# A change to a kernel

A Trainium2 kernel in raw Bass. Each change is traced through the code before it is run; then its result is given, and at the end why.

## The inputs

From the reference program:

~~~python
D_MODEL = 1024
BATCH = 1
SEQ = 512
DEPTH = 2
N_EVEN = (DEPTH + 1) // 2
N_ODD = DEPTH // 2
GLA_HEADS = 4
GLA_DK = 64
GLA_DV = 128
GLA_GATE_RANK = 16
GLA_GATE_TAU = 16.0
GLA_CHUNK = 64
DSA_HEADS = 4
DSA_HEAD_DIM = 128
IDX_HEADS = 8
IDX_DIM = 64
DSA_TOPK = 256
POOL_WINDOWS = (2, 4, 8, 16)
POOL_GROUPS = 4
POOL_CH = 128
SB_HEADS = 4
SB_HEAD_DIM = 128
BLOCK_Q = 128
ROPE_THETA = 10000.0
NORM_EPS = 1e-6
D_FF = ((8 * D_MODEL + 3 * 256 - 1) // (3 * 256)) * 256
AB_SPLITS = (GLA_HEADS * GLA_DK, GLA_HEADS * GLA_DK, GLA_HEADS * GLA_DV, GLA_GATE_RANK,
             GLA_HEADS * GLA_DV,
             DSA_HEADS * DSA_HEAD_DIM, DSA_HEADS * DSA_HEAD_DIM, DSA_HEADS * DSA_HEAD_DIM,
             IDX_HEADS * IDX_DIM, IDX_DIM, IDX_HEADS)
AB_IN = sum(AB_SPLITS)
D_MIX_AB = GLA_HEADS * GLA_DV + DSA_HEADS * DSA_HEAD_DIM
CD_SPLITS = (POOL_GROUPS * POOL_CH, SB_HEADS * SB_HEAD_DIM, SB_HEADS * SB_HEAD_DIM,
             SB_HEADS * SB_HEAD_DIM)
def setup_inputs(seed=0):
    out = dict(first_inputs(seed))
    for name, value in second_inputs(seed + 1).items():
        if name != "x":
            out[name + "_2"] = value
    for name, value in third_inputs(seed + 2).items():
        if name != "x":
            out[name + "_3"] = value
    return out
def setup_inputs(seed=0):
    import zlib
    import numpy as np
    out = dict(_drawn_inputs(seed))
    spreads = {}
    factors = {'gla_gate_b': 8.0,
     'dsa_q_norm': 3.217,
     'dsa_k_norm': 3.867,
     'ctx_3': 8.0,
     'c_ctx_3': 8.0,
     'b_mod_3': 8.0,
     'g_pre_mix_3': 7.602,
     'g_post_mix_3': 7.729,
     'g_pre_mlp_3': 7.663,
     'g_post_mlp_3': 8.0,
     'ret_decay_logit_3': 8.0,
     'sgu_w_s_3': 3.231,
     'sgu_b_s_3': 8.0,
     'sgu_norm_3': 8.0,
     'w_branch_a_3': 3.412,
     'w_branch_b_3': 3.709}
    for name, (base, spread) in spreads.items():
        noise = np.random.default_rng([zlib.crc32(name.encode()), seed]).standard_normal(out[name].shape)
        drawn = base * np.exp(spread * noise) if base else spread * noise
        out[name] = __import__('jax').numpy.asarray(drawn.astype(out[name].dtype))
    for name, factor in factors.items():
        out[name] = (out[name] * factor).astype(out[name].dtype)
    return out
~~~

## The kernel

This version passes the check below. Parts that the changes do not touch are left out, as marked.

~~~python
from contextlib import ExitStack, contextmanager
import numpy as np
import concourse.bass as bass
from concourse import mybir
F32 = mybir.dt.float32
F32R = mybir.dt.float32r
I32 = mybir.dt.int32
ALU = mybir.AluOpType
ACT = mybir.ActivationFunctionType
AX = mybir.AxisListType
P = 128
S = 512
D = 1024
KD = D // P
# ... lines 15 to 24 left out
RING = 4
SLOT = 8 * P
ADA_RING = 4
POOL = 58
SPLIT_RING = 2
ACT_ROWS = 8
TRIG = (12, 13, 10, 11)
FIRST_ROWS = (0, 2, 4, 6, 8, 14, 16, 18, 20, 22, 24, 26, 28, 34, 36, 38)
# ... lines 33 to 83 left out
def late_constants():
# ... lines 85 to 89 left out
    cols = np.tile(np.arange(64, dtype=np.float32), S // 64)
# ... lines 91 to 105 left out
VECTORS = [
    ("mix_norm", 2 * D), ("ffn_norm", 2 * D), ("ada_b", 2 * 6 * D), ("gla_gate_b", 256), ("gla_out_norm", P),
    ("dsa_q_norm", P), ("dsa_k_norm", P), ("pool_scale", 4 * P), ("sb_q_norm", P), ("sb_k_norm", P),
    ("norm_mix_2", 2 * D), ("norm_ffn_2", 2 * D), ("norm_final_2", D), ("m_conv_w_2", 4 * D), ("m_conv_b_2", D),
    ("m_head_norm_2", D), ("c_b_in_2", 2 * D), ("c_dw_w_2", CONV * D), ("c_dw_b_2", D), ("c_ln_g_2", D),
    ("c_ln_b_2", D), ("c_b_out_2", D), ("f_conv_w_2", 2 * 3 * 2 * FF), ("f_conv_b_2", 2 * 2 * FF),
    ("b_mod_3", 6 * D), ("g_pre_mix_3", D), ("g_post_mix_3", D), ("g_pre_mlp_3", D), ("g_post_mlp_3", D),
# ... lines 113 to 118 left out
STAGES = [
    ("iq", "feat", 4, 8), ("ik", "feat", 1, 8), ("dv", "tok", 4, 8), ("gv", "tok", 4, 8), ("gq", "feat", 2, 8),
# ... lines 121 to 132 left out
STAGE = {s[0]: s for s in STAGES}
# ... lines 134 to 148 left out
def projection_keys():
    keys = []
    for name, kind, tiles, _ in STAGES:
        keys += [(name, t) for t in range(tiles)]
        if name == "ik":
            keys += [("iw", t) for t in range(NB)] + [("glow", 0)]
        if name == "mqk":
# ... lines 156 to 162 stand in the diff
    for t in range(1, 10):
        k += [("stat_d", t - 1)] if t <= 8 else []
        k += [("rot_d", t - 2)] if t >= 2 else []
    k += [("kdt", t) for t in range(2)] + [("att", h) for h in range(4)]
# ... lines 167 to 172 left out
    k += [("ss", 1), ("bc", 1), ("ss", 2), ("bc", 2)]
    k += [("stat_s", t) for t in range(8)] + [("z", 0, j) for j in range(NB)]
    for slot in range(SB_SLOTS):
# ... lines 176 to 180 left out
    k += [("ss", 3), ("bc", 3), ("ss", 4), ("bc", 4)]
    k += [("acol", 0)]
    for slot in range(10):
# ... lines 184 to 190 left out
    k += [("ss", 5), ("bc", 5), ("ss", 6), ("bc", 6), ("ssc", 0), *(("dw", t) for t in range(KD)), ("lnm", 0), ("lnv", 0), ("ss", 7), ("bc", 7)]
    k += [("ss", 8), ("ss", 9), ("bc", 9), ("bc", 8)]
# ... lines 193 to 200 left out
    k += [("ht", half, b) for half in range(2) for b in range(4)]
# ... lines 202 to 230 left out
        self.banks, self.full_sem, self.empty_sem = banks, full, empty
# ... lines 232 to 238 left out
    def filled(self, key):
        return self.full_sem, self.number[key] + 1
    def emptied(self, key):
        n = self.number[key]
        return self.empty_sem[n % RING], n // RING + 1
class Chip:
    def __init__(self, nc, ctx, dram):
        self.dram = dram
        def sb(name, shape, dt=F32):
            return ctx.enter_context(nc.sbuf_tensor(name, shape, dt))
        def sem(name):
            return ctx.enter_context(nc.semaphore(name))
# ... lines 251 to 254 left out
        with ExitStack() as rows:
            self.ada = rows.enter_context(nc.sbuf_tensor("ada_ring", [P, (ADA_RING - 1) * D], F32))
            self.cond = rows.enter_context(nc.sbuf_tensor("cond", [P, 2 * D], F32))
        self.late_r = sb("late_rounded", [P, (ADA_RING + 1) * D], F32R)
        self.sq_const = sb("squares", [P, len(SQUARES) * P])
        self.other = sb("others", [P, sum(v.shape[1] for v in other_constants().values())])
        self.vec = sb("vectors", [P, NV])
# ... lines 262 to 265 left out
        self.mod = sb("mod", [P, 4 * 48])
        self.gain = sb("gain", [P, 9 * 8])
        self.acc = sb("ada_acc", [P, 8])
        self.small = sb("small", [P, 208])
# ... lines 270 to 278 left out
        with ExitStack() as mlstm:
            mlstm.enter_context(nc.sbuf_tensor("below_m_lo", [P, (KD + 36) * S], F32))
# ... lines 281 to 287 left out
        self.sgu_w = self.cond[:, 3 * S:4 * S]
        self.sgu_b = self.cond[:, 2 * S:3 * S]
        banks = [ctx.enter_context(nc.psum_tensor(n, [P, RING, S], F32)) for n in ("proj_banks", "mix_banks")]
        self.proj = Ring(banks[0], sem("proj_full"), [sem(f"proj_empty{i}") for i in range(RING)], projection_keys())
        self.mix = Ring(banks[1], sem("mix_full"), [sem(f"mix_empty{i}") for i in range(RING)], mixing_keys())
        self.landed = [sem(f"w_landed{i}") for i in range(RING)]
        self.first_rows = [sem(f"first_row{i}") for i in range(len(FIRST_ROWS))]
        self.ada_landed = [sem(f"ada_landed{i}") for i in range(ADA_RING)]
# ... lines 296 to 302 stand in the diff
            "p_head", "hm_ready", "hsq_ready", "den_abs", "u_ready", "u_centred", "u_sq", "u_normed", "u_act",
            "x_ready", "r_normed", "ctx_sq", "ctx_scaled", "hc_ready", "final_sq", "final_summed", "final_sum", "vs_var", "vs_std", "vs_ready", "lg_abs", "lg_ready", "table_arg", "table_ready",
            "pr_ready", "sgu_ready", "branch_hi", "branch_lo", "merged", "relu_ready", "mlp_raw", "mlp_hi", "mlp_mid", "grow_diag", "y_sq", "y_root", "x_new", "h10_root", "h10_diag", "h10_hi", "h10_raw", "h10_lo", "out_ready", "out_stored",
        )}
        self.first_chunk, n = {}, 0
        self.first_split, m = {}, 0
        for s in STAGES:
            self.first_chunk[s[0]] = n
# ... lines 311 to 314 left out
    def T(self, i, n=1):
        return self.pool[:, i * S:(i + n) * S]
    def X(self, k):
        return self.x[:, k * S:(k + 1) * S]
    def H(self, k):
        return self.h[:, k * S:(k + 1) * S]
    def ada_slot(self, row):
        q = row % ADA_RING
        if q < ADA_RING - 1:
            return self.ada[:, q * D:(q + 1) * D]
        return self.cond[:, D:2 * D] if row < 80 else self.T(56, 2)
    def ada_has_landed(self, row):
        return self.ada_landed[row % ADA_RING], 16 * (row // ADA_RING + 1)
    def last_mid(self, n, raw=None, rows=None):
        raw, rows = raw or self.relu_raw, rows or self.ada
# ... lines 330 to 334 left out
    def late_tile(self, i):
        src = self.ada if i < 4 else self.cond
        return src[:, (i % 4) * S:(i % 4 + 1) * S]
# ... lines 338 to 359 left out
    def ctx(self, k):
        return self.ada[:, k * CTX:(k + 1) * CTX]
    def q_scale(self, h):
        return self.small[:, 192 + NB * h:192 + NB * (h + 1)]
# ... lines 364 to 405 left out
    def x_scale(self, t):
        return self.small[:, 196 + t:197 + t]
    def y_bias(self, t, n=1):
        return self.small[:, 200 + t:200 + t + n]
    def x_bias(self, t):
        return self.small[:, 204 + t:205 + t]
# ... lines 412 to 424 left out
    def const(self, name):
        at = 0
        for k, v in other_constants().items():
            if k == name:
                return self.other[:, at:at + v.shape[1]]
            at += v.shape[1]
        raise KeyError(name)
    def v(self, name, k=0, n=1):
        return self.vec[:, VCOL[name] + k:VCOL[name] + k + n]
    def m(self, layer, part, k=0, n=1):
        at = 48 * layer + 8 * part + k
        return self.mod[:, at:at + n]
    def g(self, use, k=0, n=1):
        return self.gain[:, 8 * use + k:8 * use + k + n]
    def slot(self, chunk):
        i = chunk % RING
        return self.w[:, i * SLOT:(i + 1) * SLOT]
# ... lines 442 to 449 left out
    def link(self, ins):
        self.done(ins, self.chain)
    def done(self, ins, sem):
        ins.then_inc(sem, 1)
        self.eng.wait_ge(sem, self.next(sem))
# ... lines 455 to 459 left out
MODULATED = {0: (0, 0, 0, 1), 1: (1, 0, 3, 2), 2: (2, 1, 0, 3), 3: (3, 1, 3, 4), 9: (4, 2, 0, 6), 10: (5, 2, 3, 7)}
NORM_OF = {stage: r for r, stage in NORM_AFTER.items()}
PLAIN = {4: ("norm_mix_2", 0), 5: ("norm_ffn_2", 0), 6: ("norm_mix_2", 8), 7: ("norm_ffn_2", 8)}
PLAIN_SPLIT = (4, 5, 7)
SQ0, RSTD = 44, 54
def stat_count(norm):
    return norm if norm < 9 else norm - 1
def h_count(norm, k):
# ... lines 468 to 478 stand in the diff
    for stage in STAGES:
        name, kind, tiles, kt = stage
        first, total = c.first_chunk[name], chunks_of(stage)
        if kt == FT:
            split = c.first_split[name]
            with sp.Fori(0, 2) as i:
                for q in range(12):
                    sp.wait_ge(s["w_split"], i * 12 + (split + q - RING + 1))
                    w = pieces(kt)[q % 3] * P
                    src = d["w_" + name][bass.ds(i * 4 + q // 3, 1)].rearrange("o p f -> p (o f)")[:, (q % 3) * SLOT:(q % 3) * SLOT + w]
                    sp.dma_start(c.slot(first + q)[:, 0:w], src).then_inc(c.landed[(first + q) % RING], 16)
            continue
        looped = kind in ("loop", "branch")
# ... lines 492 to 499 stand in the diff
            use0 = proj.number[(name, 0)]
            with sp.Fori(1, total // RING) as i:
                for q in range(RING):
                    if name in SPLIT:
                        sp.wait_ge(s["w_split"], RING * (i - 1) + (c.first_split[name] + q + 1))
                    else:
                        sp.wait_ge(proj.full_sem, use0 + (RING // per) * (i - 1) + q // per + 1)
                    sp.dma_start(c.slot(first + q), d["w_" + name][bass.ds(i * RING + q, 1)].rearrange("o p f -> p (o f)")) \
                        .then_inc(c.landed[(first + q) % RING], 16)
    for t in range(NB):
        for p in range(2):
            sp.wait_ge(s["out_ready"], 2 * t + p + 1)
            sp.dma_start(d["out"][t * P:(t + 1) * P, p * S:(p + 1) * S], c.late_tile(4 * p + t)).then_inc(s["out_stored"], 16)
    sp.wait_ge(s["out_stored"], 16 * KD)
def chunk_use(c, chunk):
    name = [s[0] for s in STAGES if c.first_chunk[s[0]] <= chunk][-1]
    if name in SPLIT:
        return c.sem["w_split"], c.first_split[name] + chunk - c.first_chunk[name] + 1
    _, kind, tiles, kt = STAGE[name]
    n = chunk - c.first_chunk[name]
# ... lines 520 to 525 left out
def gpsimd_program(nc, pool, c):
    d, s = c.dram, c.sem
    row = lambda ap: ap.partition_broadcast(P)
    pool.dma_start(c.cond[:, 0:D], row(d["c"])).then_inc(s["c_loaded"], 16)
    for dst, src in (
        (c.T(31).bitcast(I32), row(d["positions"])),
        (c.wsmall[:, :], d["w_small"]), (c.gate_up[:, :], d["gla_gate_up"]), (c.m_bias[:, :], d["m_bias"]),
    ):
        pool.dma_start(dst, src).then_inc(s["setup"], 16)
    def modulation(first, count):
        dram = first + len(FIRST_ROWS)
        for q in range(ADA_RING):
            if first > 0:
                pool.wait_ge(s["ada_used"], first + q - ADA_RING + 1)
            pool.dma_start(c.ada_slot(first + q), d["ada"][dram + q]).then_inc(c.ada_landed[q], 16)
        with pool.Fori(1, count // ADA_RING) as i:
            for q in range(ADA_RING):
# ... lines 543 to 550 stand in the diff
    ):
        pool.dma_start(dst, src).then_inc(s["late"], 16)
    pool.wait_ge(s["gla_ready"], 2)
    modulation(32, 48)
    pool.wait_ge(*c.proj.filled(("up0", 2 * FT - 1)))
    pool.dma_start(c.pool_w, d["pool_w"]).then_inc(s["pool_loaded"], 16)
    pool.wait_ge(s["ada_used"], 80)
    pool.dma_start(c.cond[:, 0:D], row(d["c_3"])).then_inc(s["cond_loaded"], 16)
    pool.dma_start(c.cond[:, D:2 * D], row(d["c_ctx_3"])).then_inc(s["cond_loaded"], 16)
    modulation(80, 48)
    pool.wait_ge(s["m_lo_ready"], KD)
    pool.dma_start(c.ada[:, 0:KD * CTX].rearrange("p (k t) -> p k t", k=KD), d["ctx"].rearrange("(k p) t -> p k t", p=P)).then_inc(s["ctx_loaded"], 16)
    pool.wait_ge(*c.proj.filled(("dn2", 7)))
    for t in range(KD):
        for n, k in enumerate(range(CONV - PE_TAPS[t], CONV)):
# ... lines 566 to 569 left out
    pool.wait_ge(*c.mix.filled(("ss", 9)))
# ... lines 571 to 581 left out
def tensor_program(nc, pe, c):
    s, proj, mix, T, H, X = c.sem, c.proj, c.mix, c.T, c.H, c.X
    mm = nc.tensor.matmul
    def open_bank(ring, key):
        pe.wait_ge(*ring.may_fill(key))
        return ring.bank(key)
    def feature_tile(name, t, rhs, n=S, ready=None):
        bank = open_bank(proj, (name, t))
        per = pieces(STAGE[name][3])
        k = 0
        for q, size in enumerate(per):
            chunk = c.first_chunk[name] + t * len(per) + q
            pe.wait_ge(*c.chunk_landed(chunk))
            for i in range(size):
                if ready is not None:
                    pe.wait_ge(*ready(k))
                last = mm(bank[:, 0:n], c.slot(chunk)[:, i * P:(i + 1) * P], rhs(k), start=k == 0, stop=k == sum(per) - 1)
                k += 1
        last.then_inc(proj.full_sem, 1)
    def first_pair(name, r, lo):
        split0 = c.first_split[name]
        keep_clock(open_bank(proj, (name, 0)))
        for k in range(KD):
            pe.wait_ge(s["h_rounded"], 8 * SPLIT_NORMS.index(r) + k + 1)
            w = slice(k * P, (k + 1) * P)
# ... lines 607 to 612 left out
        for t in range(2):
            for k in range(KD):
                pe.wait_ge(s["h_ready"], h_count(r, k))
                last = mm(proj.bank((name, t)), c.hi(split0 + t)[:, k * P:(k + 1) * P], lo(k), start=False, stop=k == KD - 1)
            last.then_inc(proj.full_sem, 1)
    def pair_step(name, k, hi, lo, first=0):
# ... lines 619 to 627 left out
    def split_loop(name, hi, lo, ready, norm=None, started=False):
# ... lines 629 to 631 left out
        def four_tiles(i, first=0):
            for j in range(first, 4):
# ... lines 634 to 636 left out
                for q, size in enumerate(per):
                    n = j * len(per) + q
                    pe.wait_ge(s["w_split"], i * (4 * len(per)) + (split0 + n + 1))
                    for b in range(size):
                        if j == 0 and ready is not None and ready(k) is not None:
                            pe.wait_ge(*ready(k))
# ... lines 643 to 658 left out
        bank, n = open_bank(proj, (name, t)), c.first_split[name] + t
# ... lines 660 to 683 left out
    def token_tiles(name, part, lhs, toks=4, between=None):
        for q in range(4):
            chunk = c.first_chunk[name] + 4 * part + q
# ... lines 687 to 697 left out
    def sum_squares(key, ready, tile, count, n=S, first=0, end=None):
        bank = open_bank(mix, key) if first == 0 else mix.bank(key)
        for k in range(first, end or count):
            pe.wait_ge(*ready(k))
            last = mm(bank[:, 0:n], c.square("ones"), tile(k), start=k == 0, stop=k == count - 1)
        if end is None:
# ... lines 704 to 710 left out
    def norm(r):
        n = stat_count(r)
        if r > 0:
            keep_clock(open_bank(mix, ("ss", r)))
# ... lines 715 to 723 left out
        if r > 0:
            keep_clock(open_bank(mix, ("bc", r)))
        pe.wait_ge(s["rstd_ready"], r + 1)
        spread_rows(r, 1)
    def row_sums(r, squares, first, last):
        bank = (open_bank(mix, ("ss", r)) if first else mix.bank(("ss", r)))[0:4, 0:P]
        for j in range(NB):
            ins = mm(bank, c.const("pick")[:, 4 * j:4 * j + 4], squares[:, j * P:(j + 1) * P], start=first and j == 0,
# ... lines 732 to 734 left out
    def spread_rows(r, at):
        bank = open_bank(mix, ("bc", r))
        for j in range(NB):
            last = mm(bank[:, j * P:(j + 1) * P], c.const("sel")[0:4, j * P:(j + 1) * P], T(RSTD)[0:4, at * P:(at + 1) * P], start=True, stop=True)
        last.then_inc(mix.full_sem, 1)
    def swap(key, name, src):
        mm(open_bank(mix, key), c.square(name), src, start=True, stop=True).then_inc(mix.full_sem, 1)
    def h_ready(r):
        return lambda k: (s["h_ready"], h_count(r, k))
    def h_tok(k, t):
        return c.h[:, k * S + t * P:k * S + (t + 1) * P]
# ... lines 746 to 757 stand in the diff
                bank = open_bank(proj, ("iw", n))
                for k in range(KD):
                    last = mm(bank[:, 0:8], h_tok(k, n), c.wsmall[:, 32 * k + 16:32 * k + 24], start=k == 0, stop=k == 7)
                last.then_inc(proj.full_sem, 1)
            bank = open_bank(proj, ("glow", 0))
            for k in range(KD):
                last = mm(bank[0:16, :], c.wsmall[:, 32 * k:32 * k + 16], H(k), start=k == 0, stop=k == 7)
            last.then_inc(proj.full_sem, 1)
    def value_half(n):
        q, half = n // 2, n % 2
        chunk = c.first_chunk["dv"] + q
        pe.wait_ge(*c.chunk_landed(chunk))
        for t in range(2 * half, 2 * half + 2):
# ... lines 771 to 775 left out
    pe.wait_ge(s["iq_ready"], 5)
# ... lines 777 to 790 left out
    for name in ("gq", "gk"):
        for t in range(STAGE[name][2]):
            feature_tile(name, t, H)
    def gla_transpose(t):
        if t == 0:
            pe.wait_ge(s["gla_ready"], 2)
        bank = open_bank(mix, ("kdt", t))
# ... lines 798 to 800 left out
    def gla_scores(h):
        bank, r = open_bank(mix, ("att", h)), 64 * (h % 2)
        for n in range(NB):
            w = slice(n * P, (n + 1) * P)
# ... lines 805 to 808 left out
        bank = open_bank(mix, ("kv", t, e))
# ... lines 810 to 819 left out
        bank = open_bank(mix, ("o", h))
# ... lines 821 to 830 left out
        bank = proj.bank(("gr", t)) if half else open_bank(proj, ("gr", t))
# ... lines 832 to 863 left out
    for t in range(10):
# ... lines 865 to 875 left out
        if 2 <= t <= 5:
            pe.wait_ge(s["head_normed"], t - 1)
# ... lines 878 to 891 left out
    pe.wait_ge(s["head_roped"], 8)
# ... lines 893 to 931 left out
    def stick_scores(h):
        pe.wait_ge(s["head_normed"], 4 + h + 1)
# ... lines 934 to 937 left out
    def stick_sums(h):
        pe.wait_ge(s["sp_ready"], h + 1)
        sp = T(34 + 3 * (h % 2), 3)
# ... lines 941 to 952 left out
        bank = open_bank(mix, ("sb", h))
# ... lines 954 to 963 left out
        if slot in SB_SCORES:
            stick_scores(SB_SCORES[slot])
        if slot in SB_SUMS:
            stick_sums(SB_SUMS[slot])
        if slot in SB_VALUES:
# ... lines 969 to 977 left out
        bank, squares = open_bank(mix, ("stat_s", t - 1)), T(20 + (t - 1) % 2)
# ... lines 979 to 1005 left out
        bank = open_bank(proj, key)
# ... lines 1007 to 1011 left out
    bank = open_bank(mix, ("acol", 0))
    for j in range(NB):
        last = nc.tensor.transpose(bank[:, 4 * j:4 * j + 4], T(29)[0:4, j * P:(j + 1) * P], c.square("ident")[0:4, 0:4])
# ... lines 1015 to 1072 left out
        bank = open_bank(mix, ("dw", t - 1))
# ... lines 1074 to 1106 left out
    for t in range(9):
        if t < 8:
            if t == 0:
                pe.wait_ge(s["h_ready"], h_count(9, KD - 1))
# ... lines 1111 to 1120 left out
    pe.wait_ge(s["head_roped"], 16)
# ... lines 1122 to 1148 left out
        bank = open_bank(mix, ("grow", n))
# ... lines 1150 to 1160 left out
        bank = open_bank(mix, ("four", t))
# ... lines 1162 to 1166 left out
        bank = open_bank(mix, ("sgu", t))
# ... lines 1168 to 1174 left out
    with pe.Fori(0, 4) as i:
        for j in range(12):
# ... lines 1177 to 1180 left out
            at, count = ((0, KD), (0, KD), (0, KD), (0, 4), (4, 2), (6, 2))[g]
# ... lines 1182 to 1190 left out
    def token_stage(name, hi, lo, held, ready=None):
        chunks, first = STAGE[name][3] // 2, c.first_split[name]
        def products(n, part, q, t, whole=None):
# ... lines 1194 to 1196 left out
            for i in range(2):
                k, w = 2 * q + i, slice(i * S, (i + 1) * S)
                if part == 0 and t == 0 and ready is not None and ready(k) is not None:
                    pe.wait_ge(*ready(k))
# ... lines 1201 to 1203 left out
        for part in range(2):
            for q in range(chunks if part == 0 else chunks - 2):
                n = chunks * part + q
                pe.wait_ge(s["w_split"], first + n + 1)
# ... lines 1208 to 1213 left out
        pe.wait_ge(s["w_split"], first + 2 * chunks)
# ... lines 1215 to 1220 left out
    def half_turned(half):
        pe.wait_ge(s["h10_diag"], 2 * half + 2)
        for b in range(4):
            bank = open_bank(mix, ("ht", half, b))
            for k in range(2 * b, 2 * b + 2):
                for t in range(2 * half, 2 * half + 2):
                    at = k % 2 * 256 + t % 2 * P
                    last = mm(bank[:, at:at + P], X(k)[:, t * P:(t + 1) * P], c.token_scale(t), start=True, stop=True)
            last.then_inc(mix.full_sem, 1)
    def half_pair(half):
        cols = slice(256 * half, 256 * (half + 1))
        for k in range(KD):
            pe.wait_ge(s["h10_hi"], KD * half + k + 1)
# ... lines 1234 to 1240 left out
        for k in range(KD):
            pe.wait_ge(s["h10_lo"], KD * half + k + 1)
            for t in range(2):
                last = mm(proj.bank(("upr", t))[:, cols], c.first_up(t)[0][:, k * P:(k + 1) * P], c.H_lo(k)[:, cols], start=False,
                          stop=k == KD - 1, skip_group_check=True)
                if half == 1 and k == KD - 1:
                    last.then_inc(proj.full_sem, 1)
    for half in range(2):
        half_turned(half)
        half_pair(half)
# ... lines 1251 to 1253 left out
TRI = (0, 512, 896, 1152, 1280)
RP = (24, 25, 26, 53, 54, 55)
MIXED_M = 12
def scalar_program(nc, act, c):
    s, proj, mix, T, H, X = c.sem, c.proj, c.mix, c.T, c.H, c.X
    st = Steps(act, s["act_chain"])
    def f(out, in_, func, **kw):
        return nc.scalar.activation(out, in_, func, **kw)
    def copy_out(ring, key, dst, func=ACT.Copy, rows=P, n=S, **kw):
        act.wait_ge(*ring.filled(key))
        st.last(f(dst, ring.bank(key)[0:rows, 0:n], func, **kw), ring.emptied(key))
    eps = c.const("eps")
    def root(key, dst, count, n=S):
        copy_out(mix, key, dst, ACT.Sqrt, n=n, scale=1.0 / count, bias=eps)
    def round_h(r, k):
        act.wait_ge(s["h_raw"], 8 * PLAIN_SPLIT.index(r) + k + 1)
        st.done(f(c.norm_hi(r, k), H(k), ACT.Copy), s["h_rounded"])
    def round_chunk(name, n):
        split, chunk = c.first_split[name] + n, c.first_chunk[name] + n
# ... lines 1273 to 1279 left out
    def round_ahead(name, i, j):
        split, chunk = c.first_split[name] + j + SPLIT_RING, c.first_chunk[name] + j + SPLIT_RING
        act.wait_ge(c.landed[chunk % RING], i * 16 + 16 * (chunk // RING + 1))
        st_round(f(c.hi(split), c.slot(chunk), ACT.Copy))
    def round_down(layer):
        for n in range(SPLIT_RING, 3 * KD):
# ... lines 1286 to 1292 left out
            if layer == 3 and n >= 3 * KD - KD:
                k = n - 3 * KD + KD
                act.wait_ge(s["ctx_scaled"], k + 1)
                st.done(f(c.ctx(k), c.ctx(k), ACT.Identity, scale=c.g(6, k), bias=c.m(3, 0, k)), s["hc_ready"])
# ... lines 1297 to 1301 left out
                round_chunk(name, k + SPLIT_RING)
            if k == KD - 1:
                prepare(NORM_OF[name])
            square(NORM_OF[name], k)
    def set_table(func):
# ... lines 1307 to 1313 stand in the diff
            act.wait_ge(s["x_ready"], KD + k + 1)
        st.done(f(T(SQ0 + k), X(k), ACT.Square), s["sq_ready"])
        if r == 8:
            st.done(f(H(k), X(k), ACT.Square, scale=c.v("norm_final_2", k)), s["final_sq"])
# ... lines 1318 to 1321 left out
    def norm(r):
# ... lines 1323 to 1325 left out
                    prepare(r)
                square(r, k)
        act.wait_ge(*mix.filled(("ss", r)))
        ins = f(T(RSTD)[0:4, 0:P], mix.bank(("ss", r))[0:4, 0:P], ACT.Sqrt, scale=1.0 / D, bias=eps[0:4, :])
# ... lines 1330 to 1336 stand in the diff
                round_h(r, k)
    def final_norms():
        act.wait_ge(s["final_sum"], 1)
        both = T(RSTD)[0:4, 2 * P:3 * P]
        f(both, both, ACT.Sqrt, scale=1.0 / D, bias=c.const("eps_squared")[0:4, :]).then_inc(s["final_sum"], 1)
        f(T(RSTD)[0:4, 0:P], mix.bank(("ss", 8))[0:4, 0:P], ACT.Sqrt, scale=1.0 / D, bias=eps[0:4, :]).then_inc(mix.emptied(("ss", 8))[0], 1)
        shift_and_round(9)
    def shift_and_round(r):
        use, layer, part, ready = MODULATED[r]
        act.wait_ge(s["mod_ready"], ready)
        for k in range(KD):
            act.wait_ge(s["xn_ready"], 8 * list(MODULATED).index(r) + k + 1)
            if r in SPLIT_NORMS:
                st.done(f(c.norm_hi(r, k), H(k), ACT.Identity, bias=c.m(layer, part, k)), s["h_rounded"])
            else:
                f(H(k), H(k), ACT.Identity, bias=c.m(layer, part, k)).then_inc(s["h_ready"], 1)
    def head_stat(ring, key, raw, sq, scale=1.0):
# ... lines 1354 to 1360 stand in the diff
    act.wait_ge(s["constants"], 16 * 2)
    norm(0)
# ... lines 1363 to 1372 stand in the diff
        copy_out(proj, ("iw", n), c.small[:, 8 + 8 * n:16 + 8 * n], n=8, scale=(8 ** -0.5) * (64 ** -0.5))
    copy_out(proj, ("glow", 0), T(53)[0:16, :], rows=16)
    n = 0
    for b in range(1, NB):
        for h in range(8):
            if n >= 2:
                act.wait_ge(s["idx_used"], n - 1)
            copy_out(mix, ("idx", b, h), T(20 + n % 2)[:, 0:P * (b + 1)], ACT.Relu, n=P * (b + 1))
            n += 1
    for t in range(4):
        copy_out(proj, ("dv", t), T(34 + t))
    for t in range(2):
        act.wait_ge(*mix.filled(("gate", t)))
        f(T(54 + t), mix.bank(("gate", t)), ACT.Identity, bias=c.v("gla_gate_b", t))
        st.last(f(T(56 + t), mix.bank(("gate", t)), ACT.Abs, bias=c.v("gla_gate_b", t)), mix.emptied(("gate", t)))
    st.link(f(T(56, 2), T(56, 2), ACT.Exp, scale=-1.0))
    st.done(f(T(56, 2), T(56, 2), ACT.Ln, bias=c.const("one")), s["gate_ready"])
    for t in range(4):
        copy_out(proj, ("gv", t), T(30 + t))
    for t in range(2):
        copy_out(proj, ("gq", t), T(26 + t), scale=64 ** -0.5)
    for t in range(2):
        copy_out(proj, ("gk", t), T(28 + t))
    for n in range(2, 4):
        trig(n)
    for t in range(2):
        act.wait_ge(s["span_ready"], t + 1)
# ... lines 1400 to 1403 left out
        last = T(56 + t).rearrange("p (n c) -> p n c", c=CHUNK)[:, :, CHUNK - 1:CHUNK]
        st.done(f(c.small[:, 40 + 8 * t:48 + 8 * t].unsqueeze(2), last, ACT.Exp, scale=1 / 16), s["decay_ready"])
    for t in range(9):
        if 2 <= t < 4:
            act.wait_ge(s["head_normed"], t - 1)
# ... lines 1409 to 1416 left out
    for t in range(2):
        copy_out(mix, ("kdt", t), T(14 + t))
# ... lines 1419 to 1421 left out
    def gla_evict(key):
# ... lines 1423 to 1425 left out
        if kind == "stat_o":
            copy_out(mix, ("stat_o", 0), T(52)[:, 0:P], ACT.Sqrt, n=P, scale=1.0 / P, bias=eps)
        if kind == "gr" and key[2] == 1:
            copy_out(proj, ("gr", t), T(22 + t))
# ... lines 1430 to 1476 left out
    for t in range(9):
        if t < 8:
            if 2 <= t < 4:
                act.wait_ge(s["head_normed"], 4 + t - 1)
# ... lines 1481 to 1499 left out
        st.link(f(l, l, ACT.Exp, scale=-1.0))
        st.done(f(l, l, ACT.Ln, bias=c.const("one")), s["z_ready"])
# ... lines 1502 to 1508 left out
    for slot in range(SB_SLOTS):
# ... lines 1510 to 1516 left out
        if slot in SB_SCORES:
            softplus_parts(SB_SCORES[slot])
        if slot in SB_SUMS:
            stick_weights(SB_SUMS[slot])
        if slot in SB_VALUES:
# ... lines 1522 to 1557 left out
    def round_head(h):
        for k in range(2):
            act.wait_ge(s["mixed"], 4 + 2 * h + k + 1)
            f(c.mout_hi(2 * h + k), H(2 * h + k), ACT.Copy).then_inc(s["m_hi"], 1)
    for slot in range(12):
# ... lines 1563 to 1632 left out
    for k in range(KD):
        act.wait_ge(s["u_normed"], k + 1)
        st.done(f(H(k), T(11 + k), ACT.Silu, scale=c.v("c_ln_g_2", k), bias=c.v("c_ln_b_2", k)), s["u_act"])
        f(c.cout_hi(k), H(k), ACT.Copy).then_inc(s["u_hi"], 1)
# ... lines 1637 to 1653 left out
    for t in range(8):
        if t >= 2:
            act.wait_ge(s["head_roped"], 8 + t - 1)
# ... lines 1657 to 1666 left out
        for n, (at, width) in enumerate(TABLES):
# ... lines 1668 to 1711 left out
    def gate_tiles(i, last=False):
# ... lines 1713 to 1729 left out
    gate_tiles(3, last=True)
# ... lines 1731 to 1734 left out
        st.link(f(c.y_bias(0, NB), c.y_stat(0, 0, NB), ACT.Identity, scale=1.0 / D, bias=eps))
    def root_token(stage, t, junk):
        square_token(stage, 1, t, junk)
        st.done(f(c.y_scale(t), c.y_stat(1, t), ACT.Sqrt, scale=1.0 / D, bias=c.y_bias(t)), s["y_root"])
# ... lines 1739 to 1744 left out
        st.done(f(c.x_scale(t), c.x_stat(1, t), ACT.Sqrt, scale=1.0 / D, bias=c.x_bias(t)), s["h10_root"])
# ... lines 1746 to 1749 left out
    def round_half(half):
        use, layer, part, ready = MODULATED[10]
        cols = slice(256 * half, 256 * (half + 1))
        if half == 0:
            act.wait_ge(s["mod_ready"], ready)
        for k in range(KD):
            act.wait_ge(*mix.filled(("ht", half, k // 2)))
# ... lines 1757 to 1780 left out
    def relu_tiles(i, last=False):
# ... lines 1782 to 1823 left out
TAPS_BEFORE = [sum(PE_TAPS[:t]) for t in range(KD + 1)]
PAD = S + CONV - 1
def diagonal(c, t, n):
    at = (TAPS_BEFORE[t] + n) * P
# ... lines 1828 to 1831 left out
def vector_program(nc, dve, c):
    s, proj, mix, T, H, X, small = c.sem, c.proj, c.mix, c.T, c.H, c.X, c.small
    st = Steps(dve, s["dve_chain"])
    v = nc.vector
    def tt(out, a, b, op):
        return v.tensor_tensor(out, a, b, op)
# ... lines 1838 to 1843 left out
    def ada_row(row, cond, column):
        dve.wait_ge(*c.ada_has_landed(row))
        w = c.ada_slot(row)
        v.tensor_tensor_reduce(w, w, cond, 1.0, 0.0, ALU.mult, ALU.add, column).then_inc(s["ada_used"], 1)
# ... lines 1848 to 1852 left out
    def add_bias(layer, first, n, bias, at):
        cols = c.mod[:, 48 * layer + first:48 * layer + first + n]
        st.link(tt(cols, cols, c.v(bias, at + first, n), ALU.add))
# ... lines 1856 to 1867 left out
    def inverse_root(r):
        dve.wait_ge(*mix.emptied(("ss", r)))
        st.done(v.reciprocal(T(RSTD)[0:4, P:2 * P], T(RSTD)[0:4, 0:P]), s["rstd_ready"])
# ... lines 1871 to 1881 left out
    def scale_tiles(r):
        dve.wait_ge(*mix.filled(("bc", r)))
        rstd = mix.bank(("bc", r))
        for k in range(KD):
            if r in MODULATED:
                st.done(stt(H(k), X(k), c.g(MODULATED[r][0], k), rstd, ALU.mult, ALU.mult), s["xn_ready"])
            else:
                name, at = PLAIN[r]
# ... lines 1890 to 1892 left out
                else:
                    ins.then_inc(s["h_ready"], 1)
                    dve.wait_ge(s["h_ready"], h_count(r, k))
        dve.sem_inc(*mix_release(mix, ("bc", r)))
        if r in SPLIT_NORMS:
            for k in range(KD):
                dve.wait_ge(s["h_rounded"], 8 * SPLIT_NORMS.index(r) + k + 1)
                hi = c.norm_hi(r, k).bitcast(F32)
                if r in MODULATED:
                    use, layer, part, _ = MODULATED[r]
                    ins = stt(c.norm_lo(r, k), H(k), c.m(layer, part, k), hi, ALU.add, ALU.subtract)
                else:
                    ins = tt(c.norm_lo(r, k), H(k), hi, ALU.subtract)
                ins.then_inc(s["h_ready"], 1)
                dve.wait_ge(s["h_ready"], h_count(r, k))
    def rest_chunk(name, n):
        split, chunk = c.first_split[name] + n, c.first_chunk[name] + n
# ... lines 1910 to 1912 left out
    def rest_ahead(name, i, j):
        split, chunk = c.first_split[name] + j + SPLIT_RING, c.first_chunk[name] + j + SPLIT_RING
# ... lines 1915 to 1922 left out
    def residual(stage, gate=None, bias=None, after=None):
        r = [r for r in NORM_AFTER if NORM_AFTER[r] == stage][0]
        for k in range(KD):
# ... lines 1926 to 1934 left out
            elif bias is not None:
                ins = stt(X(k), proj.bank(key), bias(k), X(k), ALU.add, ALU.add)
# ... lines 1937 to 1943 left out
    def rotation_table(n):
# ... lines 1945 to 1948 left out
        st.link(ts(T(42), T(42), ROUND, ALU.add, ROUND, ALU.subtract))
        st.link(stt(out, T(42), -TURN[0], T(41), ALU.mult, ALU.add))
        st.link(stt(out, T(42), -TURN[1], out, ALU.mult, ALU.add))
        st.link(stt(out, T(42), -TURN[2], out, ALU.mult, ALU.add))
# ... lines 1953 to 1968 stand in the diff
        rotation_table(n)
    dve.wait_ge(s["trig_ready"], 2)
    st.link(ts(T(13), T(13), c.const("sign_i"), ALU.mult))
    def rotate(key, dst, src, cos, sin, tmp, sem):
        dve.wait_ge(*mix.filled(key))
        st.last(tt(tmp, mix.bank(key), sin, ALU.mult), mix.emptied(key))
        st.link(tt(dst, src, cos, ALU.mult))
        st.done(tt(dst, dst, tmp, ALU.add), sem)
    for t in range(5):
        rotate(("rot_i", t), T(t), T(5 + t), T(12), T(13), T(31), s["iq_ready"])
# ... lines 1979 to 1981 left out
    for b in range(1, NB):
# ... lines 1983 to 1985 left out
        for h in range(8):
            rel, w = T(20 + n % 2), small[:, 8 + 8 * b + h:9 + 8 * b + h]
            dve.wait_ge(*mix.emptied(("idx", b, h)))
            if h == 0:
                st.link(ts(score[:, 0:P * b], rel[:, 0:P * b], w, ALU.mult))
                st.done(stt(score[:, P * b:width], rel[:, P * b:width], w, c.square("causal_neg"), ALU.mult, ALU.add), s["idx_used"])
            else:
                st.done(stt(score[:, 0:width], rel[:, 0:width], w, score[:, 0:width], ALU.mult, ALU.add), s["idx_used"])
            n += 1
    top8 = small[:, 120:128]
# ... lines 1996 to 2005 left out
    dve.wait_ge(s["gate_ready"], 1)
    for t in range(2):
# ... lines 2008 to 2013 left out
        st.done(tt(g.rearrange("p (n c) -> p n c", c=CHUNK), bn[:, :, CHUNK - 1:CHUNK].broadcast_to([P, NCH, CHUNK]),
                   bn, ALU.subtract), s["span_ready"])
# ... lines 2016 to 2018 left out
    for t in range(2):
        dve.wait_ge(s["decay_ready"], t + 1)
# ... lines 2021 to 2024 left out
        st.done(tt(T(26 + t), T(26 + t), e[3], ALU.mult), s["gla_ready"])
# ... lines 2026 to 2119 left out
    def ada_in_loop(i, q, layer, ctx):
# ... lines 2121 to 2128 left out
        v.tensor_tensor_reduce(w, w, c.cond[:, 0:D], 1.0, 0.0, ALU.mult, ALU.add, c.acc[:, q:q + 1]).then_inc(s["ada_used"], 1)
        dve.wait_ge(s["ada_used"], i * 4 + row + 1)
    def ada_columns(i, layer, ctx):
        done = 11 * (layer - 1)
        for n in range(2 if ctx else 1):
            to = 48 * layer if n == 0 else 3 * 48
            v.tensor_copy(c.mod[:, bass.ds(i * 4 + to, 4)], c.acc[:, 4 * n:4 * n + 4]).then_inc(s["ada_copied"], 1)
# ... lines 2136 to 2184 left out
    def pooled(g):
        dve.wait_ge(*proj.emptied(("cu", g)))
        src = T(g)
        for n in range(g + 1):
            sh, dst = 2 ** n, T(4 + n % 2)
            st.link(tt(dst[:, sh:S], src[:, sh:S], src[:, 0:S - sh], ALU.add))
            st.link(v.tensor_copy(dst[:, 0:sh], src[:, 0:sh]))
            src = dst
# ... lines 2193 to 2209 left out
    def softplus(h):
        z, sp = T(28 + 3 * (h % 2), 3)[:, 0:TRI[4]], T(34 + 3 * (h % 2), 3)[:, 0:TRI[4]]
# ... lines 2212 to 2230 left out
    for slot in range(SB_SLOTS):
        if slot < 8:
            rest_s(8 + slot + SPLIT_RING)
        if slot in SB_SUMS:
            stick_left(SB_SUMS[slot])
        if slot in SB_SOFT:
            softplus(SB_SOFT[slot])
        if slot in SB_VALUES:
# ... lines 2239 to 2255 left out
        bank = proj.bank(("mqk", t))
# ... lines 2257 to 2318 left out
    for slot in range(12):
# ... lines 2320 to 2430 left out
    def final_norms():
        both = T(RSTD)[0:4, 2 * P:3 * P]
        dve.wait_ge(*mix.filled(("ss", 9)))
        st.link(ts(both, mix.bank(("ss", 8))[0:4, 0:P], EPS, ALU.mult))
        tt(both, both, mix.bank(("ss", 9))[0:4, 0:P], ALU.add).then_inc(s["final_sum"], 1)
        dve.wait_ge(s["final_sum"], 2)
        dve.sem_inc(*mix_release(mix, ("ss", 9)))
        st.done(v.reciprocal(T(RSTD)[0:4, 3 * P:4 * P], both), s["rstd_ready"])
        dve.wait_ge(*mix.emptied(("ss", 8)))
        st.done(v.reciprocal(T(RSTD)[0:4, P:2 * P], T(RSTD)[0:4, 0:P]), s["rstd_ready"])
        scale_tiles(9)
        dve.wait_ge(*mix.filled(("bc", 8)))
        for k in range(KD):
            st.done(stt(X(k), X(k), c.v("norm_final_2", k), mix.bank(("bc", 8)), ALU.mult, ALU.mult), s["x_ready"])
        dve.sem_inc(*mix_release(mix, ("bc", 8)))
# ... lines 2446 to 2455 left out
    own, before, after = (T(at, 2)[:, 0:width] for at, width in TABLES)
# ... lines 2457 to 2499 left out
    for t in range(2):
        key = ("sgu", t)
        dve.wait_ge(*mix.filled(key))
        for g in range(2):
            r = slice(64 * g, 64 * g + 64)
            bias = c.sgu_b[r, (2 * t + g) * P:(2 * t + g + 1) * P].unsqueeze(1).broadcast_to([64, NB, P])
# ... lines 2506 to 2525 left out
    def branch_tiles(i, last=False):
        for n in range(2):
# ... lines 2528 to 2530 left out
            for g in range(3):
# ... lines 2532 to 2534 left out
                dst = out if g == 0 else T(30)
                tt(dst, proj.banks[:, u % RING, :], T(24 + 3 * n + g), ALU.mult).then_inc(proj.empty_sem[u % RING], 1)
# ... lines 2537 to 2548 left out
    branch_tiles(3, last=True)
    def rest_to(name, n, parts):
        dve.wait_ge(s["w_rounded"], c.first_split[name] + n + 1)
        hi, lo = parts
        tt(lo, c.slot(c.first_chunk[name] + n), hi.bitcast(F32), ALU.subtract).then_inc(s["w_split"], 1)
# ... lines 2554 to 2567 left out
    def split_half(half):
        use, layer, part, _ = MODULATED[10]
        for b in range(4):
            dve.wait_ge(s["h10_hi"], KD * half + 2 * b + 2)
# ... lines 2572 to 2575 left out
            dve.sem_inc(*mix_release(mix, ("ht", half, b)))
            for k in range(2 * b, 2 * b + 2):
                cols = slice(256 * half, 256 * (half + 1))
# ... lines 2579 to 2601 left out
    def square_tiles(i, last=False):
        for j in range(4):
# ... lines 2604 to 2612 left out
            at = i * (4 * S)
# ... lines 2614 to 2677 left out
def lay_out(a):
# ... lines 2679 to 2704 left out
    small = np.concatenate([ab[:, 1024:1040], ab[:, 3664:3672], mw[:, 3072:3080]], 1)
# ... lines 2706 to 2733 left out
~~~

## The check

Each version is built for the chip and then run in the instruction-level simulator with its race detector on. The run must end, and the outputs must be finite and agree with the reference within bounds. A version can fail by a data race, a semaphore race, a deadlock, NaN or inf, wrong values, a read of memory that it has not written, or a refusal by the build. The simulator fills memory that was never written with NaN and refuses most reads of bytes that still belong to an earlier tile.

## Change 1, to the kernel above

~~~diff
--- before.py
+++ after.py
@@ -156,7 +156,7 @@
             keys += [("mi", 0), ("mf", 0)]
     return keys
 def mixing_keys():
-    k = [("ss", 0), ("bc", 0)]
+    k = [("ss", 0), ("bc", 0), ("shifts", 0)]
     k += [("rot_i", t) for t in range(5)]
     k += [("idx", b, h) for b in range(1, NB) for h in range(8)]
     k += [("gate", t) for t in range(2)]
@@ -296,7 +296,7 @@
         self.sem = {n: sem(n) for n in (
             "x_loaded", "c_loaded", "constants", "squares_in", "setup", "late", "pool_loaded", "dft_loaded", "cond_loaded", "ctx_loaded", "late_tables", "act_chain", "dve_chain",
             "sq_summed", "rstd_ready", "cond_ready", "pos_ready", "trig_ready", "ada_used", "ada_copied", "ada_first", "mod_ready", "sq_ready", "xn_ready", "h_ready",
-            "iq_ready", "idx_used", "gate_ready", "span_ready", "decay_ready", "gla_ready", "head_normed", "head_roped",
+            "shift_ready", "iq_ready", "idx_used", "gate_ready", "span_ready", "decay_ready", "gla_ready", "head_normed", "head_roped",
             "state_ready", "gla_var", "gr_ready", "mixed", "max_ready", "p_ready", "pn_ready",
             "gla_hi", "gla_lo", "dsa_hi", "pool_hi", "sb_hi", "m_hi", "m_lo_ready", "u_hi", "u_lo", "merged_hi", "merged_lo", "pooled", "z_ready", "k_scaled", "sp_ready", "lw_ready", "w_ready", "wneg_ready",
             "diag_ready", "convolved", "conv_init", "conv_act", "mid_raw", "mid_rounded", "mid_ready", "w_rounded", "w_split", "w_used", "h_raw", "h_rounded", "m_gate", "m_rows", "m_guard", "e_arg", "e_ready",
@@ -468,11 +468,12 @@
     return 8 * (norm if norm < 8 else norm - 1) + k + 1
 def sync_program(nc, sp, c):
     d, s = c.dram, c.sem
-    for dst, src in ((c.other, d["others"]), (c.vec, d["vectors"])):
-        sp.dma_start(dst[:, :], src).then_inc(s["constants"], 16)
-    sp.dma_start(c.x[:, :].rearrange("p (k t) -> p k t", k=KD), d["x"].rearrange("(k p) t -> p k t", p=P)).then_inc(s["x_loaded"], 16)
-    for r in range(ACT_ROWS, len(FIRST_ROWS)):
-        sp.dma_start(c.T(FIRST_ROWS[r], 2), d["ada"][r]).then_inc(c.first_rows[r], 16)
+    sp.dma_start(c.other[:, :], d["others"]).then_inc(s["constants"], 16)
+    for half in range(2):
+        k = slice(half * KD // 2, (half + 1) * KD // 2)
+        sp.dma_start(c.x[:, :].rearrange("p (k t) -> p k t", k=KD)[:, k, :], d["x"].rearrange("(k p) t -> p k t", p=P)[:, k, :]) \
+            .then_inc(s["x_loaded"], 16)
+    sp.dma_start(c.vec[:, :], d["vectors"]).then_inc(s["constants"], 16)
     proj = c.proj
     def load(stage, n, chunk):
         sp.dma_start(c.slot(chunk), d["w_" + stage][n]).then_inc(c.landed[chunk % RING], 16)
@@ -492,8 +493,13 @@
         for n in range(RING if looped else total):
             if first + n >= RING:
                 sp.wait_ge(*chunk_use(c, first + n - RING))
+            if RING <= first + n < RING + 3:
+                sp.wait_ge(*c.mix.filled(("shifts", 0)))
             load(name, n, first + n)
             if first + n == 1:
+                for r in range(ACT_ROWS):
+                    sp.dma_start(c.T(FIRST_ROWS[r], 2), d["ada"][r]).then_inc(c.first_rows[r], 16)
+            if first + n == 3:
                 sp.dma_start(c.sq_const[:, :], d["squares"]).then_inc(s["squares_in"], 16)
         if looped:
             per = len(pieces(kt))
@@ -543,8 +549,8 @@
                 pool.wait_ge(s["ada_used"], i * ADA_RING + (first + q - ADA_RING + 1))
                 pool.dma_start(c.ada_slot(first + q), d["ada"][bass.ds(i * ADA_RING + (dram + q), 1)].rearrange("o p f -> p (o f)")) \
                     .then_inc(c.ada_landed[q], 16)
+    pool.wait_ge(c.first_rows[-1], 16)
     pool.wait_ge(c.first_rows[ACT_ROWS - 1], 16)
-    pool.wait_ge(c.first_rows[-1], 16)
     modulation(0, 32)
     for dst, src in (
         (c.sgu_norm[:, :], row(d["sgu_norm"])), (c.small[:, 0:8], row(d["decay"])),
@@ -746,12 +752,20 @@
     pe.wait_ge(s["constants"], 16 * 2)
     norm(0)
     pe.wait_ge(s["squares_in"], 16)
-    for t in range(6):
-        if t < 5:
-            feature_tile(*(("iq", t) if t < 4 else ("ik", 0)), H, ready=h_ready(0))
-        if t >= 1:
-            pe.wait_ge(*proj.emptied(("iq", t - 1) if t < 5 else ("ik", 0)))
-            swap(("rot_i", t - 1), "swap32", T(5 + t - 1))
+    for t in range(3):
+        feature_tile("iq", t, H, ready=(lambda k: (s["xn_ready"], k + 1)) if t == 0 else None)
+    pe.wait_ge(s["shift_ready"], 1)
+    bank = open_bank(mix, ("shifts", 0))
+    for t in range(3):
+        for k in range(KD):
+            last = mm(bank[:, t:t + 1], c.slot(c.first_chunk["iq"] + t)[:, k * P:(k + 1) * P], c.m(0, 0, k), start=k == 0, stop=k == KD - 1)
+    last.then_inc(mix.full_sem, 1)
+    feature_tile("iq", 3, H, ready=h_ready(0))
+    for t in range(1, 6):
+        if t == 4:
+            feature_tile("ik", 0, H)
+        pe.wait_ge(*proj.emptied(("iq", t - 1) if t < 5 else ("ik", 0)))
+        swap(("rot_i", t - 1), "swap32", T(5 + t - 1))
         if t == 4:
             pe.wait_ge(s["setup"], 16 * 4)
             for n in range(NB):
@@ -1307,7 +1321,7 @@
         st.link(f(c.small[:, 160:161], eps, func))
     def square(r, k):
         if r == 0:
-            act.wait_ge(s["x_loaded"], 16)
+            act.wait_ge(s["x_loaded"], 16 * (1 + 2 * k // KD))
         elif r in NORM_AFTER:
             act.wait_ge(*proj.emptied((NORM_AFTER[r], k)))
         else:
@@ -1330,7 +1344,7 @@
         ins.then_inc(mix.emptied(("ss", r))[0], 1)
         if r in SPLIT_UP:
             round_chunk(SPLIT_UP[r], 1)
-        if r in MODULATED:
+        if r in MODULATED and r > 0:
             shift_and_round(r)
         elif r in SPLIT_NORMS:
             for k in range(KD):
@@ -1354,7 +1368,7 @@
         act.wait_ge(*ring.filled(key))
         f(raw, ring.bank(key), ACT.Copy, scale=scale)
         st.last(f(sq, ring.bank(key), ACT.Square), ring.emptied(key))
-    for r in range(ACT_ROWS):
+    for r in range(ACT_ROWS, len(FIRST_ROWS)):
         act.dma_start(T(FIRST_ROWS[r], 2), c.dram["ada"][r]).then_inc(c.first_rows[r], 16)
     act.wait_ge(s["c_loaded"], 16)
     st.done(f(c.cond[:, 0:D], c.cond[:, 0:D], ACT.Silu), s["cond_ready"])
@@ -1363,10 +1377,18 @@
     def trig(n):
         act.wait_ge(s["pos_ready"], n + 1)
         st.done(f(T(TRIG[n]), T(TRIG[n]), ACT.Sin), s["trig_ready"])
+    act.wait_ge(s["shift_ready"], 1)
+    act.wait_ge(*proj.filled(("iq", 2)))
+    for k in range(KD):
+        f(H(k), H(k), ACT.Identity, bias=c.m(0, 0, k)).then_inc(s["h_ready"], 1)
+    shifts = c.small[:, 176:179]
+    copy_out(mix, ("shifts", 0), shifts, n=3)
+    act.wait_ge(s["setup"], 16 * 4)
+    for t in range(3):
+        copy_out(proj, ("iq", t), T(5 + t), ACT.Identity, bias=shifts[:, t:t + 1])
     for n in range(2):
         trig(n)
-    act.wait_ge(s["setup"], 16 * 4)
-    for t in range(5):
+    for t in range(3, 5):
         key = ("iq", t) if t < 4 else ("ik", 0)
         copy_out(proj, key, T(5 + t))
     for n in range(NB):
@@ -1953,16 +1975,20 @@
         if phase:
             st.link(ts(out, out, phase, ALU.add))
         st.done(ts(out, out, 3.1415925, ALU.min, -3.1415925, ALU.max), s["pos_ready"])
+    def first_rows(first, end):
+        for r in range(first, end):
+            dve.wait_ge(c.first_rows[r], 16)
+            at = FIRST_ROWS[r]
+            st.link(v.tensor_tensor_reduce(T(at, 2), T(at, 2), c.cond[:, 0:D], 1.0, 0.0, ALU.mult, ALU.add, c.mod[:, r:r + 1]))
     dve.wait_ge(s["cond_ready"], 1)
-    for r, at in enumerate(FIRST_ROWS):
-        if r == len(FIRST_ROWS) - 2:
-            inverse_root(0)
-        dve.wait_ge(c.first_rows[r], 16)
-        st.link(v.tensor_tensor_reduce(T(at, 2), T(at, 2), c.cond[:, 0:D], 1.0, 0.0, ALU.mult, ALU.add, c.mod[:, r:r + 1]))
+    first_rows(ACT_ROWS, len(FIRST_ROWS))
     dve.wait_ge(s["constants"], 16 * 2)
-    add_bias(0, 0, 16, "ada_b", 0)
+    add_bias(0, 8, 8, "ada_b", 0)
     gains(0, 0, 1, "mix_norm", 0)
     norm(0)
+    first_rows(0, ACT_ROWS)
+    cols = c.mod[:, 0:8]
+    st.done(tt(cols, cols, c.v("ada_b", 0, 8), ALU.add), s["shift_ready"])
     dve.wait_ge(s["setup"], 16 * 4)
     st.link(v.tensor_copy(T(40), T(31).bitcast(I32)))
     for n in range(2):
~~~

### Trace

1. The hunks in order.
 - `mixing_keys`: adds ("shifts", 0) as mix key 2. It takes bank 2 of 4, and every later key moves up by one.
 - Semaphores: adds `shift_ready`.
 - SP head: x arrives in two DMAs, both incrementing `x_loaded`; vectors come last; the rows move away from this queue.
 - SP chunk loop: chunks 4, 5 and 6 also wait for shifts. Ada rows 0..7 load after chunk 1, squares after chunk 3.
 - Pool: two waits are swapped.
 - PE: iq 0..2 run on the unshifted H, then three one-column products, then iq 3, ik and the swaps.
 - ACT: `square(0,k)` waits for 16 or 32; the norm-0 shift is postponed; ACT loads rows 8..15; the evictions of iq 0..2 add a bias.
 - DVE: rows 8..15 come first, then the bias and gains, `norm(0)`, rows 0..7, and `shift_ready`. The call `inverse_root(0)` disappears.

2. Mix ring numbers. ss0 is n=0, bc0 is 1, shifts is 2, and rot_i 0..4 are 3..7. PE opens them in that order: `norm(0)`, shifts, then the swaps. ACT empties shifts with `copy_out(mix, ("shifts", 0), shifts, n=3)`, one increment of `mix_empty2`. rot_i 3 (n=6) is the next key on bank 2 and follows it. Numbers are computed from keys, so the displacement carries through the printed users.

3. Shift products. The weights are `c.slot(c.first_chunk["iq"] + t)`, slots 0, 1, 2. Could chunk 4, 5 or 6 overwrite them? `RING <= first + n < RING + 3` covers exactly 4, 5, 6 and waits for `mix.filled(("shifts", 0))`. The three products use columns 0, 1 and 2 of one bank. Each group finishes its eight matmuls before the next start clears the bank's bits, and by the Trainium skill's PSUM page only bits are cleared, so the finished column keeps its data. The moving operand `c.m(0,0,k)` is a [128,1] SBUF column, mod 0..7. It is written by rows 0..7 and the bias add before `shift_ready`, on which PE waits.

4. H in place. Tile iq 0 reads H(k) after `xn_ready` k+1; iq 1 and 2 follow the complete set. ACT changes H(k) only after `proj.filled(("iq", 2))`, and matmuls complete in program order, so all three tiles have finished reading. iq 3 waits for `h_ready`. Algebra: W(xn) + W(shift) equals W(xn + shift), and each copy adds column t. H is sound.

5. Can SP deadlock? It issues chunks 0 and 1, rows 0..7, chunks 2 and 3, then squares, none behind the shift wait. Chunk 4 waits for shifts, which need rows 0..7, already issued. ik 0 needs chunk 4, and comes after shifts on PE. No cycle here.

6. Tile reuse. Rows 0..7 occupy T(0) to T(17) in part. ACT writes T(5..7) only after `shift_ready`, which follows DVE's reads of rows 0..7. Rows 8..15 lie at T(20..29) and T(34..39); positions are in T(31), outside both. `c.small[:, 176:179]` lies inside the 208 columns; other users of those columns are in left-out lines.

7. The split of x. SP issues half 0 and half 1 back to back, both with `.then_inc(s["x_loaded"], 16)`, nothing between them. ACT in `square(0,k)` waits for `16 * (1 + 2 * k // KD)`:
 - k=0: 16*(1+0) = 16.
 - k=3: 16*(1+6//8) = 16.
 - k=4: 16*(1+8//8) = 32.
 - k=7: 16*(1+14//8) = 32.
 The waits at 32 cover both DMAs. The wait at 16 is meant for half 0 only, X(0..3).

8. Does 16 name half 0? The Trainium skill's DMA page says each DMA runs on up to 16 engines that finish independently, one +1 each, and that when two DMAs in flight share a semaphore, a later DMA's early completions can fill the earlier one's count. It also says completion is not FIFO per issuing engine. So 16 can be reached by 15 increments of half 0 and one of half 1, or by half 1 alone. ACT then squares X(0..3) with nothing in this wait ordering that read after half 0's last bytes. Does another line close it? The ACT waits printed in front are `c_loaded` and `constants` at 32. `constants` covers others, before x, and vectors, after x. `c_loaded` does not order half 0; whether `constants` does, through vectors, is left open here. The old code had one x DMA, so 16 was the full count.

9. The neighbouring style agrees: `landed`, `first_rows` and `ada_landed` give each in-flight buffer its own semaphore. Shared ones such as `setup` (16*4) and `constants` (16*2) have printed waits for the full total. The x wait at 16 is the exception.

10. Removed block: `inverse_root(0)` waited for `emptied(("ss", 0))` and raised `rstd_ready` to 1. PE waits `rstd_ready` for r+1 = 1 before `spread_rows(0, 1)`. Does DVE's `norm(0)` call it instead? That body is left out and unchanged. Had it also called it before the change, `rstd_ready` would have stood at 2 after norm 0, meeting PE's wait for norm 1 too soon. That points towards `norm` skipping it for r=0, in which case PE would now stall at bc 0 and DVE with it. This rests on inference about hidden lines.

11. Pool swap: both waits are still performed before `modulation(0, 32)`, so their order changes nothing.

12. Ranking. The partial count on `x_loaded` is met at ACT's first square, before any use of `rstd_ready`, and stands wholly in printed lines. The probable stall at bc 0 comes later. The forecast is a semaphore race on `x_loaded` at 16, with the deadlock as second candidate.

Verdict before the run: it fails with a semaphore race (chance of passing: 4 in 100).

### Result

The version deadlocked.

~~~text
DeadlockException: Deadlock detected!
simulate(): machine quiescent with 13 timeline(s) still parked — deadlock:
  Core 0: DVE waits for PE, PE waits for DVE.
  The program has branches, so an instruction said to be still to come may never run.
  Core 0: DVE is stuck at I-13327 (TensorScalarPtr, kernel.py:1865): mix_full (Sem105) is 1 and must be >= 2. PE I-1649 (Matmult, kernel.py:744) would add 1, but comes 4 instructions after I-1645, where PE is stuck; 301 more instructions would add to it.
  Core 0: PE is stuck at I-1645 (EventSemaphore, just before kernel.py:744): rstd_ready (Sem148) is 0 and must be >= 1. DVE I-14358 (Reciprocal, kernel.py:1892) would add 1, but comes 650 instructions after I-13327
~~~

## Trying a fix

Step 10 found it: PE waits for `rstd_ready` 1 before bc 0, DVE for `mix_full` 2; the next reciprocal is 650 instructions on. Restore `inverse_root(0)` before `norm(0)`. Step 8's partial count on `x_loaded` is separate; half 1 gets its own count, here the idle `out_stored`.

~~~diff
--- before.py
+++ after.py
@@ -473,5 +473,5 @@
         k = slice(half * KD // 2, (half + 1) * KD // 2)
         sp.dma_start(c.x[:, :].rearrange("p (k t) -> p k t", k=KD)[:, k, :], d["x"].rearrange("(k p) t -> p k t", p=P)[:, k, :]) \
-            .then_inc(s["x_loaded"], 16)
+            .then_inc(s[("x_loaded", "out_stored")[half]], 16)
     sp.dma_start(c.vec[:, :], d["vectors"]).then_inc(s["constants"], 16)
     proj = c.proj
@@ -517,5 +517,5 @@
             sp.wait_ge(s["out_ready"], 2 * t + p + 1)
             sp.dma_start(d["out"][t * P:(t + 1) * P, p * S:(p + 1) * S], c.late_tile(4 * p + t)).then_inc(s["out_stored"], 16)
-    sp.wait_ge(s["out_stored"], 16 * KD)
+    sp.wait_ge(s["out_stored"], 16 * (KD + 1))
 def chunk_use(c, chunk):
     name = [s[0] for s in STAGES if c.first_chunk[s[0]] <= chunk][-1]
@@ -1322,5 +1322,5 @@
     def square(r, k):
         if r == 0:
-            act.wait_ge(s["x_loaded"], 16 * (1 + 2 * k // KD))
+            act.wait_ge(s["x_loaded" if k < KD // 2 else "out_stored"], 16)
         elif r in NORM_AFTER:
             act.wait_ge(*proj.emptied((NORM_AFTER[r], k)))
@@ -1986,4 +1986,5 @@
     add_bias(0, 8, 8, "ada_b", 0)
     gains(0, 0, 1, "mix_norm", 0)
+    inverse_root(0)
     norm(0)
     first_rows(0, ACT_ROWS)
~~~

ACT empties ss 0 without needing DVE, so `inverse_root(0)` can run and release bc 0. Each half of x then has a full count of 16. The eight output stores come long after ACT's wait, and the last wait becomes 144. Remaining risks are left-out users of `out_stored`, of `small` columns 176 to 178 or of x, and later faults that the deadlock hid. A pass is more likely than not. Chance of passing: 77 in 100.

The patched version passed the check.

The run confirms that the patched version ends with correct outputs; it was not run on a chip. The restored call cures the deadlock. The two x counts give each half of x a full count of 16, but no run tested that hunk alone. `out_stored` now serves two purposes, so its name misleads; its last wait grows from 128 to 144. That left-out lines do not use it was a guess. The split of x and the postponed shift are kept.

## Why change 1 failed

The deciding rule comes from the code and the message: a wait needs an increment that can be reached. Before the change, the row loop held `inverse_root(0)` at `r == len(FIRST_ROWS) - 2`, in front of DVE's `norm(0)`. A chip would hang as well, since the Trainium skill's page on debugging hangs names an unsatisfiable set of semaphore waits as a cause of hangs.

The trace in hindsight. Step 10 found the removed call and the stall but rested them on "inference about hidden lines", and step 12 ranked them second. The argument in step 10 itself went further than that. Had DVE's `norm(0)` also called `inverse_root(0)`, the old kernel would have reached `rstd_ready` 2 after norm 0, meeting PE's wait for norm 1 early. Step 10 stated this and did not give it its full weight: such a deadlock does not depend on timing.

Step 12 also forecast a report on `x_loaded`; the run reported the deadlock instead. The shared count in steps 7 and 8 departs from the advice of the Trainium skill's DMA page, one semaphore for each slot in flight: taken alone, `x_loaded` can reach 16 before half 0 has landed. But ACT first waits for `constants` at 32, and vectors was issued after both halves of x on the same queue; by the same page each engine's increment lands only after that engine's earlier writes. The deadlocked run had passed ACT's waits on `x_loaded` without a report: `mix_full` stood at 1, which needs all eight squares.

Step 6 is loose about the end: row 7 is `c.T(18, 2)`, so rows 0..7 reach T(19), not T(17). Its conclusion stands.

To carry over. When a loop is rewritten as a helper, list each call embedded in the old loop with the semaphore it raises, and find who now meets every wait on it. Use the passing kernel's counts to decide whether a hidden body could already make that increment.
